# A change to a kernel

A Trainium2 kernel in raw Bass. Each change is traced through the code before it is run; then its result is given, and at the end why.

## The inputs

From the reference program:

~~~python
D_MODEL = 2048
BATCH = 1
SEQ = 512
DEPTH = 1
D_MIX = D_MODEL
NSA_HEADS = 8
NSA_KV_HEADS = 2
NSA_GROUP = NSA_HEADS // NSA_KV_HEADS
NSA_HEAD_DIM = 128
NSA_WIDTH = NSA_HEADS * NSA_HEAD_DIM
NSA_KV_WIDTH = NSA_KV_HEADS * NSA_HEAD_DIM
CMP_BLOCK = 32
CMP_STRIDE = 16
SLC_BLOCK = 64
SLC_TOP_N = 16
WINDOW = 512
SLC_QBLK = 64
WIN_QBLK = 128
RWKV_WIDTH = D_MIX - NSA_WIDTH
RWKV_HEAD_DIM = 64
RWKV_HEADS = RWKV_WIDTH // RWKV_HEAD_DIM
DECAY_LORA = 64
AAA_LORA = 64
SHIFT_COLS = 3 * RWKV_WIDTH + DECAY_LORA + AAA_LORA
NUM_BUCKETS = 32
MAX_DISTANCE = 1024
NORM_EPS = 1e-6
RWKV_GN_EPS = 64e-5
COL_Q = NSA_WIDTH
COL_KV = 6 * NSA_KV_WIDTH
COL_GATE = 3 * NSA_HEADS
COL_ZA = NSA_WIDTH
COL_ZB = RWKV_WIDTH
IN_COLS = COL_Q + COL_KV + COL_GATE + COL_ZA + SHIFT_COLS + COL_ZB
DEPTH_2 = 2
CHUNK = 64
Q_BLOCK = 128
N_MIXERS = 2
EPS = 1e-6
A_HEADS = 16
A_NOPE = 128
A_ROPE = 64
A_QK = A_NOPE + A_ROPE
A_V = 128
A_Q_LORA = 512
A_KV_LORA = 512
A_WIDTH = A_HEADS * A_V
def setup_inputs(seed=0):
    out = dict(first_inputs(seed))
    for name, value in second_inputs(seed + 1).items():
        if name != "x":
            out[name + "_2"] = value
    return out
def setup_inputs(seed=0):
    import zlib
    import numpy as np
    out = dict(_drawn_inputs(seed))
    spreads = {}
    factors = {'cmp_pos_k': 8.0,
     'rwkv_ln_b': 3.672,
     'a_norm_2': 8.0,
     'a_q_norm_2': 8.0,
     'a_kv_norm_2': 8.0,
     'a_q_gain_2': 8.0,
     'a_k_gain_2': 8.0,
     'b_norm_2': 4.89,
     'b_q_gain_2': 8.0,
     'b_k_gain_2': 8.0,
     'b_lambda_q2_2': 36.07,
     'b_lambda_k2_2': 9.693,
     'b_subln_2': 178.058,
     'b_lambda_q1_2': 2.824,
     'b_lambda_k1_2': 5.071}
    for name, (base, spread) in spreads.items():
        noise = np.random.default_rng([zlib.crc32(name.encode()), seed]).standard_normal(out[name].shape)
        drawn = base * np.exp(spread * noise) if base else spread * noise
        out[name] = __import__('jax').numpy.asarray(drawn.astype(out[name].dtype))
    for name, factor in factors.items():
        out[name] = (out[name] * factor).astype(out[name].dtype)
    return out
~~~

## The kernel

This version passes the check below. Parts that the changes do not touch are left out, as marked.

~~~python
from contextlib import ExitStack, contextmanager
import numpy as np
import concourse.bass as bass
from concourse import mybir
F32 = mybir.dt.float32
F32R = mybir.dt.float32r
I32 = mybir.dt.int32
ALU = mybir.AluOpType
ACT = mybir.ActivationFunctionType
AX = mybir.AxisListType.X
P = 128
T = 512
# ... lines 13 to 281 left out
def norm(k, n, gain, src=None, dst=0, add=False, ahead=None, prefetch=None):
# ... lines 283 to 289 left out
    with nc.Block() as block:
# ... lines 291 to 308 left out
        if ahead is not None:
            @block.sync
            def _(sp):
                for i in range(2):
                    j = (k.nt + i) % 2
                    sp.wait_ge(k.w_split, k.nt + i + 1)
                    for to, frm in ahead(k.WRAW[j], i):
# ... lines 316 to 462 left out
def layer1_tiles(st, w):
# ... lines 464 to 478 left out
    first = len(order)
# ... lines 480 to 484 left out
    return order, first
# ... lines 486 to 498 left out
def nsa(k, st, tiles, ntile, res_out):
# ... lines 500 to 531 left out
    h_mm, c_c, s_s, hb, o_mm, o_c = (k.sem("cmp_" + x) for x in ("hidden", "const", "sigmoid", "silu", "out", "copied"))
# ... lines 533 to 556 left out
    with nc.Block() as block:
# ... lines 558 to 725 left out
        def _(act):
# ... lines 727 to 732 left out
            def sigmoid(t):
                kind, c, _ = tiles[t]
                act.wait_ge(st.s_used, 2 * t + 2)
                bank = B[FBK[t % 2]]
                if kind == "gates":
                    A(TM[0:NGATE, :], bank[0:NGATE, :], ACT.Sigmoid).then_inc(a_sig, 1)
                    return
                h = c - ZA0
                if h >= 2:
                    act.wait_ge(s_out, h - 1)
                A(Z[:, h % 2, :], bank[:, :], ACT.Sigmoid).then_inc(a_sig, 1)
# ... lines 744 to 767 left out
            for t in range(SET):
# ... lines 769 to 774 left out
                if t == where[G0]:
                    sigmoid(t)
# ... lines 777 to 779 left out
            for n in range(NALL):
# ... lines 781 to 785 left out
                if t is not None and tiles[t][0] == "za":
                    sigmoid(t)
# ... lines 788 to 792 left out
        def _(dve):
            V = nc.vector
            TTn, STT, TS = V.tensor_tensor, V.scalar_tensor_tensor, V.tensor_scalar
            def evac(t):
                kind, c, _ = tiles[t]
                dve.wait_ge(st.s_used, 2 * t + 2)
                bank = B[FBK[t % 2]][:, :]
                if kind == "cmp":
                    out = KV[t // 2][:, t % 2, :]
                elif kind == "keys":
                    out = KK[:, (c - KS0) // 4, c % 2, :]
                elif kind == "values":
                    n = 2 * ((c - VS0) // 4) + c % 2
                    if n >= 2:
                        dve.wait_ge(v_t, n - 1)
                    out = EV[:, n % 2, :]
                elif kind == "query":
                    h = c - Q0
                    if h >= 2:
                        dve.wait_ge(s_mm, NI * (h - 1))
                    elif h == 0:
                        dve.wait_ge(h_mm, 2)
                    out = Q[:, h % 2, :]
                elif kind == "feature":
                    m = features.index(t)
                    if m >= 2:
                        dve.wait_ge(ev_out[m % 2], 16 * (m // 2))
                    else:
                        dve.wait_ge(v_t, 4)
                    out = EV[:, m % 2, :]
                else:
                    dve.wait_ge(a_sig, sigmoids.index(t) + 1)
                    if kind == "gates":
                        V.tensor_copy(TM[0:NGATE, :], TM[0:NGATE, :]).then_inc(evac_d, 1)
                    else:
                        z = Z[:, (c - ZA0) % 2, :]
                        TTn(z, bank, z, ALU.mult).then_inc(evac_d, 1)
                    return
                V.tensor_copy(out, bank).then_inc(evac_d, 1)
# ... lines 832 to 906 left out
            for t in range(SET):
                for u in (2 * t, 2 * t + 1):
                    st.split_low(dve, u + 3)
                evac(t)
# ... lines 911 to 915 left out
            for n in range(NALL):
# ... lines 917 to 922 left out
                if t is not None:
                    evac(t)
# ... lines 925 to 934 left out
        self.n = {e: len(names) for e, names in order.items()}
        self.next = dict.fromkeys(order, 0)
    def wait(self, eng, i, *steps):
        for s in steps if i >= 0 else ():
            e, name = s.split(".")
            eng.wait_ge(self.sem[e], i * self.n[e] + self.order[e][name])
    def did(self, instruction, e, name):
        assert self.order[e][name] == self.next[e] % self.n[e] + 1, (e, name, self.next[e] % self.n[e])
        self.next[e] += 1
        instruction.then_inc(self.sem[e], 1)
def rwkv(k, st, tiles, first, OU):
    nc, d = k.nc, k.d
    room = Room(k, 8 * T)
    take = room.take
    def chunks(n):
        return take(n * T).rearrange("p (n c f) -> p n c f", n=n, f=CH)
    AR = take(2 * T).rearrange("p (j t) -> p j t", t=T)
    TOK = chunks(5)
    BON2 = [take(T) for _ in range(2)]
    WC2 = [take(NCH) for _ in range(2)]
    TW = take(T)
    W2 = take(P)
    GTI, HB, ST = (take(T).rearrange("p (c f) -> p c f", f=CH) for _ in range(3))
    flat = take(3 * (T + 1))
    IN = flat.rearrange("p (n t) -> p n t", t=T + 1)
    M = take(3 * T).rearrange("p (n t) -> p n t", t=T)
    LW, AS, KK, SQN, L = (take(T) for _ in range(5))
    DT, RB = L, SQN
    EW, EWI, EWP = (flat[:, n * T:(n + 1) * T] for n in range(3))
    X = take(T).rearrange("p (c f) -> p c f", f=CH)
    SQ = take(T)
    VB = SQ
    Z = take(T)
    GB = take(4 * T).rearrange("p (c j f) -> p c j f", j=4, f=CH)
    TT = take(2 * T).rearrange("p (h j c f) -> p h j c f", h=2, j=2, f=CH)
    P1TA = take(2 * T).rearrange("p (c j f) -> p c j f", j=2, f=CH)
    LOT = [x.rearrange("p (c f) -> p c f", f=CH) for x in (take(T), take(T))]
    RQ = take(4 * 2 * TB).rearrange("p (n b e) -> p n b e", n=4, e=2)
    OMK = take(NPAIR)
    QT, Y = take(T), take(T)
    EV = room.tiles(2)
    NL = len(LEVELS)
    C, B = k.c, k.PSB
    DECAY = -float(np.exp(-0.5))
    HC = NCH // 2
    heads, halves, levels = range(2), range(2), range(1, NL)
    A_, B_, K_, V_ = 1, 2, 3, 4
    N = Marks(k, "rwkvp",
              pe=["zw", "za", "ss", "rk", "tV", "tB", "tK", "tA", "bs"],
              act=["sgw", "sga", "sqk", "root", "rb", "ew", "ewi", "ewp", "am", "tokV", "tokB", "tokK", "tokA"],
              dve=["z0", "dr", "mr", "dk", "mk", "dv", "mv", "nmax", "nrec", "scan", "lp", "kn", "ba", "bt", "kp", "kt", "at", "rt", "bo", "wc", "bon"])
    G = Marks(k, "rwkvg", pe=["g0", "g1", "g2", "g3", "lm"], dve=["gb0", "gb1", "gb2", "gb3", "t0a", "tt0a", "t0b"])
    S = Marks(k, "rwkvs",
              pool=[f"lot{l}" for l in levels],
              pe=[f"{x}{h}{l}" for l in levels[:-1] for x in "xt" for h in halves] + ["uv"] + [f"{x}{h}{NL - 1}" for x in "xt" for h in halves] + ["pt0", "pt1", "gt0", "h0", "gt1", "h1", "q", "y"] + [f"s{c}" for c in range(1, NCH - 1)] + ["yf"],
              act=[f"xc{h}{l}" for l in levels for h in halves] + ["uvc", "ptc0", "ptc1"],
              dve=[f"ta{h}{l}" for l in levels for h in halves] + ["gti", "hb", "qt"] + [f"su{c}" for c in range(1, NCH - 1)])
    E = Marks(k, "rwkvy", pe=["cen", "var", "vt"], act=["yy", "sqy", "yc", "vsqrt", "vb", "xh"], dve=["ve", "vrec", "yn", "yb", "yz", "xl"])
    w_in, w_m, w_t, col_zero = k.sem("rwkv_lora_in"), k.sem("rwkv_lora_mixed"), k.sem("rwkv_lora_tanh"), k.sem("rwkv_col_zero")
    ld, z_in = k.sem("rwkv_in"), k.sem("rwkv_z_in")
    s_store = [k.sem(f"rwkv_stored{j}") for j in range(2)]
# ... lines 996 to 1003 stand in the diff
    assert first + PRE + sum(NT) == len(tiles)
    where = {c: t for t, (_, c, _) in enumerate(tiles)}
    sigmoids = [t for t in range(first, len(tiles)) if tiles[t][0] == "zb"]
    def unit(i, j):
        return 2 * (first + PRE + sum(NT[:i])) + j if j < 2 * NT[i] else None
    def tile(i, j):
        return first + PRE + sum(NT[:i]) + j if j < NT[i] else None
    def stored(eng, t):
        m = t - first
        eng.wait_ge(s_store[m % 2], 16 * (m // 2) + 16)
    def blk(b):
        return slice(b * P, (b + 1) * P)
    def rows(e):
        return slice(64 * e, 64 * e + 64)
    def tok(c):
        return slice(c * CH, (c + 1) * CH)
    def lev(n, c=NCH):
        return C("lev", n * CH, (n + 1) * CH).unsqueeze(1).broadcast_to([P, c, CH])
    def eye(c):
        return C("eye").unsqueeze(1).broadcast_to([P, c, CH])
    with nc.Block() as block:
        @block.sync
        def _(sp):
            sp.dma_start(IN[:, 0, 1:T + 1], k.PROJ[WA0, :, :]).then_inc(w_in, 16)
            sp.wait_ge(w_m, 2)
            def load(i):
                N.wait(sp, i - 1, "pe.bs", "dve.wc")
                for c0 in (R0, K0, V0):
                    if where[c0 + i] >= first:
                        stored(sp, where[c0 + i])
                for n, c0 in enumerate((R0, K0, V0)):
                    sp.dma_start(IN[:, n, 1:T + 1], k.PROJ[c0 + i, :, :]).then_inc(ld, 16)
                for e, w in ((0, "rwkv_w2"), (1, "rwkv_a2")):
                    sp.dma_start(W2[rows(e), :], d[w][0, :, i * P:(i + 1) * P]).then_inc(ld, 16)
            def gate(i):
                E.wait(sp, i - 1, "dve.xl")
                if 1 <= i <= NPAIR - KEPT:
                    sp.wait_ge(o_spill, 32 * i)
                stored(sp, where[ZB0 + i])
                sp.dma_start(Z, k.PROJ[ZB0 + i, :, :]).then_inc(z_in, 16)
            def store(t):
                sp.wait_ge(evac_d, t - first + 1)
                m = (t - first) % 2
                sp.dma_start(k.PROJ[tiles[t][1], :, :], EV[:, m, :]).then_inc(s_store[m], 16)
            def spill(i):
                E.wait(sp, i, "dve.xl")
                for x, buf in enumerate((SQ, Z)):
                    sp.dma_start(k.MIXD[x][NPAIR + i, :, :], buf).then_inc(o_spill, 16)
            load(0)
            for u in range(2 * first, 2 * (first + PRE)):
                st.load(sp, u + 4)
                if u % 2 == 0 and u > 2 * first:
                    store(u // 2 - 1)
            store(first + PRE - 1)
            for i in range(NPAIR):
                if i + 1 < NPAIR:
                    load(i + 1)
                for j in range(4):
                    if unit(i, j) is not None:
                        st.load(sp, unit(i, j) + 4)
                    if j == 0 and i and tile(i - 1, 1) is not None:
# ... lines 1065 to 1083 left out
            for m in range(2):
                sp.wait_ge(s_store[m], 16 * ((len(tiles) - first + 1 - m) // 2))
# ... lines 1086 to 1096 left out
        def _(pe):
# ... lines 1098 to 1109 left out
            def piece(i, j):
# ... lines 1111 to 1114 left out
                if u % 2 == 0 and j % 2 == 0 and t > first:
                    pe.wait_ge(evac_d, t - first)
                st.matmuls(pe, u, B[FBK], k.XHT, k.XLT, 8 * (u % 2), u % 2 == 0, u % 2 == 1, j % 2)
            def out_half(n, part):
                i = NPAIR - 1
                if part == 0:
                    if n == 0:
                        pe.wait_ge(xa_back, 32)
                        pe.wait_ge(evac_d, len(tiles) - first)
# ... lines 1124 to 1126 left out
            def ahead(j):
                u = 2 * first + j
                if j % 2 == 0 and j:
                    pe.wait_ge(evac_d, j // 2)
                st.matmuls(pe, u, B[FBK], k.XHT, k.XLT, 8 * (u % 2), u % 2 == 0, u % 2 == 1)
# ... lines 1132 to 1207 left out
            def increments(i):
                for h in halves:
                    S.wait(pe, i, f"act.ptc{h}")
                    if h == 0:
                        S.wait(pe, i, f"dve.ta1{NL - 1}")
                    cs = range(HC * h, HC * h + HC)
                    S.did(each(cs, lambda c, e: mm(B[2][rows(e), tok(c)], P1TA[rows(e), c, 1, :], TOK[rows(e), B_, c, :], start=True, stop=True)), "pe", f"gt{h}")
                    def one(c, e, n):
                        if n:
                            return mm(B[3][rows(e), tok(c)], TOK[rows(e), B_, c, :], P1TA[rows(e), c, 0, :], start=False, stop=True)
                        return mm(B[3][rows(e), tok(c)], TOK[rows(e), K_, c, :], TOK[rows(e), V_, c, :], start=True, stop=False)
                    S.did(both(cs, one), "pe", f"h{h}")
            def outputs(i):
                S.did(each(range(NCH), lambda c, e: mm(B[0][rows(e), tok(c)], P1TA[rows(e), c, 1, :], GB[rows(e), c, 1, :], start=True, stop=True)), "pe", "q")
                E.wait(pe, i - 1, "dve.ve")
                def one(c, e, n):
                    if n:
                        return mm(B[5][rows(e), tok(c)], TOK[rows(e), V_, c, :], GB[rows(e), c, 3, :], start=False, stop=False)
                    return mm(B[5][rows(e), tok(c)], P1TA[rows(e), c, 0, :], GB[rows(e), c, 1, :], start=(c == 0), stop=False)
                S.did(both(range(NCH), one), "pe", "y")
            def state(i, c):
                S.wait(pe, i, "dve.hb" if c == 1 else f"dve.su{c - 1}")
                prev = HB[:, 0, :] if c == 1 else ST[:, c, :]
                S.did(each((c,), lambda c, e: mm(B[1][rows(e), 0:CH], GTI[rows(e), c, :], prev[rows(e), :], start=True, stop=True)), "pe", f"s{c}")
            def from_state(i):
                S.wait(pe, i, "dve.qt", f"dve.su{NCH - 2}")
                def one(c, e):
                    st = HB[rows(e), 0, :] if c == 1 else ST[rows(e), c, :]
                    return mm(B[5][rows(e), tok(c)], st, QT[rows(e), tok(c)], start=False, stop=(c == NCH - 1))
                S.did(each(range(1, NCH), one), "pe", "yf")
            def centred(i):
                E.wait(pe, i, "act.yy")
                if i + 1 < NPAIR:
                    N.wait(pe, i + 1, "dve.bon")
                else:
                    S.wait(pe, i, "act.uvc")
                E.did(mm(B[7][:, :], C("cen"), Y, start=True, stop=True), "pe", "cen")
            def variances(i):
                E.wait(pe, i, "act.sqy")
                for b in range(TB):
                    last = mm(B[5][:, 2 * b:2 * b + 2], SQ[:, blk(b)], C("cmask"), start=True, stop=True)
                E.did(last, "pe", "var")
            def out_roots(i):
                E.wait(pe, i, "act.vb")
                if i + 2 < NPAIR:
                    N.wait(pe, i + 2, "dve.nmax")
                E.wait(pe, i - 1, "dve.yn")
                for b in range(TB):
                    last = nc.tensor.transpose(B[6][:, blk(b)], VB[:, blk(b)], C("ident"))
                E.did(last, "pe", "vt")
            ahead(1)
            decays(0, 0)
            ahead(2)
            decays(0, 1)
            key_sums(0)
            ahead(3)
            key_roots(0)
            ahead(4)
            values_turned(0)
            bs_turned(0)
            ks_turned(0)
# ... lines 1269 to 1279 stand in the diff
                piece(i, 1)
                for l in levels:
                    products(i, l)
                    if l > 1:
                        piece(i, l)
                    if not more and l in (2, 4):
                        out_half(0, l // 2 - 1)
                    sums(i, l)
                    if l == 4:
                        value_scores(i)
                    if l == 1 and tail:
                        centred(i - 1)
                    if l in (2, 3) and more:
                        decays(i + 1, l - 2)
                    if l == 3 and tail:
                        variances(i - 1)
                    if l == 4 and more:
                        key_sums(i + 1)
                solved(i)
                piece(i, 6)
                increments(i)
                outputs(i)
                state(i, 1)
                if tail:
                    out_roots(i - 1)
                if more:
                    key_roots(i + 1)
                state(i, 2)
                if more:
                    values_turned(i + 1)
                state(i, 3)
                state(i, 4)
                if more:
                    bs_turned(i + 1)
                state(i, 5)
                state(i, 6)
                piece(i, 7)
                if more:
                    ks_turned(i + 1)
                    as_turned(i + 1)
                from_state(i)
                if more:
                    bonus_sums(i + 1)
                    for g in range(4):
                        gram(i + 1, g)
                    lower(i + 1)
            out_half(1, 0)
            centred(NPAIR - 1)
            out_half(1, 1)
            variances(NPAIR - 1)
            out_half(2, 0)
            out_roots(NPAIR - 1)
            out_half(2, 1)
            for part in range(2):
                out_half(3, part)
        @block.scalar
        def _(act):
            A = nc.scalar.activation
            act.wait_ge(w_m, 2)
            A(TW[0:64, :], TW[0:64, :], ACT.Tanh).then_inc(w_t, 1)
            def gates(i, e):
# ... lines 1341 to 1351 left out
            def sigmoid(t):
                if t is None or tiles[t][0] != "zb":
                    return
                m = t - first
                act.wait_ge(st.s_used, 2 * t + 2)
                if m >= 2:
                    act.wait_ge(s_store[m % 2], 16 * (m // 2))
                A(EV[:, m % 2, :], B[FBK][:, :], ACT.Sigmoid).then_inc(a_sig, 1)
# ... lines 1360 to 1363 left out
                N.did(A(SQN, M[:, 1, :], ACT.Square, scale=k.prm("k_k", i)), "act", "sqk")
            def root(i):
                N.wait(act, i, "dve.nmax")
                N.did(A(RQ[:, 1, :, :], RQ[:, 0, :, :], ACT.Sqrt), "act", "root")
            def wide(ap):
                return ap.unsqueeze(3).broadcast_to([P, TB, 2, CH])
            def spread(i):
                N.wait(act, i, "dve.nrec", "pe.ss")
                N.did(A(RB.rearrange("p (b e f) -> p b e f", b=TB, e=2), wide(RQ[:, 0, :, :]), ACT.Copy), "act", "rb")
            def exps(i):
                N.wait(act, i, "dve.lp")
                N.did(A(EW, L, ACT.Exp, scale=DECAY), "act", "ew")
                N.did(A(EWI, L, ACT.Exp, scale=-DECAY), "act", "ewi")
                N.did(A(EWP, EWP, ACT.Exp, scale=DECAY), "act", "ewp")
                N.wait(act, i, "act.ewi", "act.sga")
                N.did(A(L, AS, ACT.Identity, scale=k.prm("k_a", i), bias=OMK[:, i:i + 1]), "act", "am")
            def token_major(i, n, x):
                N.wait(act, i, "pe.t" + x)
                S.wait(act, i - 1, "pe.y")
                N.did(A(TOK[:, n, :, :], B[6 if x in "AB" else 7][:, :].rearrange("p (c f) -> p c f", f=CH), ACT.Copy), "act", "tok" + x)
            def out_copy(i):
                S.wait(act, i, "pe.yf")
                E.wait(act, i - 1, "act.xh", "dve.xl")
                E.did(A(Y, B[5][:, :], ACT.Copy), "act", "yy")
            def out_squares(i):
                E.wait(act, i, "pe.cen")
                E.wait(act, i - 1, "pe.vt")
                if 1 <= i <= NPAIR - KEPT:
                    act.wait_ge(o_spill, 32 * i)
                E.did(A(SQ, B[7][:, :], ACT.Square), "act", "sqy")
                E.did(A(Y, B[7][:, :], ACT.Copy), "act", "yc")
            def out_root(i):
                E.wait(act, i, "dve.ve")
                E.did(A(RQ[:, 3, :, :], RQ[:, 2, :, :], ACT.Sqrt), "act", "vsqrt")
            def out_spread(i):
                E.wait(act, i, "dve.vrec", "pe.var")
                E.did(A(VB.rearrange("p (b e f) -> p b e f", b=TB, e=2), wide(RQ[:, 2, :, :]), ACT.Copy), "act", "vb")
            def high(i):
                E.wait(act, i, "dve.yz")
                if i < NPAIR - KEPT:
                    E.wait(act, i, "pe.vt")
                    x = r32(SQ)
                else:
                    act.wait_ge(st.s_used, NU)
                    x = k.XH[:, i + NPAIR, :]
                E.did(A(x, Y, ACT.Copy), "act", "xh")
            def ahead(j):
                st.split_high(act, 2 * first + j + 3)
            ahead(0)
            gates(0, 0)
            ahead(1)
            gates(0, 1)
            squares(0)
            ahead(2)
            root(0)
            spread(0)
            ahead(3)
            exps(0)
            token_major(0, V_, "V")
            ahead(4)
            token_major(0, B_, "B")
# ... lines 1425 to 1433 stand in the diff
                    out_copy(i - 1)
                for l in levels:
                    for h in halves:
                        S.wait(act, i, f"pe.x{h}{l}")
                        if l == 1:
                            S.wait(act, i - 1, f"pe.t{h}{NL - 1}")
                        S.did(A(X[:, HC * h:HC * h + HC, :], B[h][:, 0:HC * CH].rearrange("p (c f) -> p c f", f=CH), ACT.Copy), "act", f"xc{h}{l}")
                    if l in (1, 2, 4):
                        split(i, l // 2)
                    if l == 2 and not more:
                        st.split_high(act, W0 + 3)
                    if l == 2 and tail:
                        out_squares(i - 1)
                    if l in (3, 4) and more:
                        gates(i + 1, l - 3)
                    if l == 3:
                        sigmoid(tile(i, 0))
                    if l == 4 and more:
                        squares(i + 1)
                S.wait(act, i, "pe.uv")
                S.wait(act, i - 1, "pe.pt1")
                S.did(A(TOK[:, 0, :, :], B[7][:, :].rearrange("p (c f) -> p c f", f=CH), ACT.Copy), "act", "uvc")
                if tail:
                    out_root(i - 1)
                if more:
                    root(i + 1)
                for h in halves:
                    S.wait(act, i, f"pe.pt{h}")
                    S.wait(act, i - 1, "pe.y")
                    S.did(A(P1TA[:, HC * h:HC * h + HC, :, :], B[h][:, :].rearrange("p (c j f) -> p c j f", j=2, f=CH), ACT.Copy), "act", f"ptc{h}")
                split(i, 3)
                if tail:
                    out_spread(i - 1)
                if more:
                    spread(i + 1)
                    exps(i + 1)
                    token_major(i + 1, V_, "V")
                if tail:
                    high(i - 1)
                if more:
                    token_major(i + 1, B_, "B")
                    token_major(i + 1, K_, "K")
                    token_major(i + 1, A_, "A")
                sigmoid(tile(i, 1))
            i = NPAIR - 1
            out_copy(i)
            out_squares(i)
            out_root(i)
            out_spread(i)
            st.split_high(act, W0 + 4)
            high(i)
            st.split_high(act, W0 + 5)
        @block.vector
        def _(dve):
            V = nc.vector
            TTn, STT, TS = V.tensor_tensor, V.scalar_tensor_tensor, V.tensor_scalar
            V.memset(IN[:, 0, 0:1], 0.0).then_inc(col_zero, 1)
            dve.wait_ge(w_in, 16)
            dve.wait_ge(col_zero, 1)
            TTn(M[:, 0, :], IN[:, 0, 0:T], IN[:, 0, 1:T + 1], ALU.subtract).then_inc(w_m, 1)
            dve.wait_ge(w_m, 1)
# ... lines 1495 to 1598 left out
                E.did(TS(RQ[:, 2, :, :], B[5][:, 0:2 * TB].rearrange("p (b e) -> p b e", e=2), 1.0 / 64, GN_EPS, ALU.mult, ALU.add), "dve", "ve")
            def out_recip(i):
                E.wait(dve, i, "act.vsqrt")
                E.did(V.reciprocal(RQ[:, 2, :, :], RQ[:, 3, :, :]), "dve", "vrec")
            def out_normed(i):
                E.wait(dve, i, "pe.vt")
                E.did(STT(out=Y, in0=Y, scalar=k.prm("ln_w", i), in1=B[6][:, :], op0=ALU.mult, op1=ALU.mult), "dve", "yn")
            def out_bonus(i):
                E.wait(dve, i, "dve.yn")
                E.did(STT(out=Y, in0=Y, scalar=k.prm("ln_b", i), in1=BON2[i % 2], op0=ALU.add, op1=ALU.add), "dve", "yb")
            def out_gated(i):
                E.wait(dve, i, "dve.yb")
                dve.wait_ge(z_in, i * 16 + 16)
                E.did(TTn(Y, Y, Z, ALU.mult), "dve", "yz")
            def low(i):
                E.wait(dve, i, "act.xh")
                hi, lo = (SQ, r32(Z)) if i < NPAIR - KEPT else (f32(k.XH[:, i + NPAIR, :]), k.XL[:, i + NPAIR, :])
                E.did(TTn(lo, Y, hi, ALU.subtract), "dve", "xl")
            def split(i, j):
                if unit(i, j) is not None:
                    st.split_low(dve, unit(i, j) + 3)
            def evac(t):
                if t is None:
                    return
                m = t - first
                dve.wait_ge(st.s_used, 2 * t + 2)
                ev, bank = EV[:, m % 2, :], B[FBK][:, :]
                if tiles[t][0] == "zb":
                    dve.wait_ge(a_sig, sigmoids.index(t) + 1)
                    TTn(ev, bank, ev, ALU.mult).then_inc(evac_d, 1)
                else:
                    if m >= 2:
                        dve.wait_ge(s_store[m % 2], 16 * (m // 2))
                    V.tensor_copy(ev, bank).then_inc(evac_d, 1)
            def ahead(j):
                st.split_low(dve, 2 * first + j + 3)
            ahead(0)
            zero(0)
            mixed(0, 0)
            mixed(0, 1)
            ahead(1)
            mixed(0, 2)
            evac(first)
            ahead(2)
            key_means(0)
            key_recip(0)
            ahead(3)
            scan(0)
            evac(first + 1)
            unit_keys(0)
            rates(0)
            scaled_keys(0)
            ahead(4)
            decayed_keys(0)
            removals(0)
            ahead(5)
            queries(0)
            bonus(0)
            evac(first + 2)
            put_bonus(0)
            gram(0)
# ... lines 1660 to 1665 stand in the diff
                    level(i, 0, l)
                    if more and l == 2:
                        zero(i + 1)
                    if more and l == 5:
                        key_means(i + 1)
                    level(i, 1, l)
                    if l in (1, 2, 4):
                        split(i, l // 2)
                    if l == 2 and not more:
                        st.split_low(dve, W0 + 3)
                    if more and l in (2, 3, 4):
                        mixed(i + 1, l - 2)
                    if l == 3:
                        evac(tile(i, 0))
                    if tail and l == 4:
                        out_means(i - 1)
                if tail:
                    out_recip(i - 1)
                if more:
                    key_recip(i + 1)
                    scan(i + 1)
                state_inputs(i)
                split(i, 3)
                state(i, 1)
                if tail:
                    out_normed(i - 1)
                state(i, 2)
                if more:
                    unit_keys(i + 1)
                if tail:
                    out_bonus(i - 1)
                state(i, 3)
                if more:
                    rates(i + 1)
                state(i, 4)
                if tail:
                    out_gated(i - 1)
                if more:
                    scaled_keys(i + 1)
                state(i, 5)
                if more:
                    decayed_keys(i + 1)
                    removals(i + 1)
                state(i, 6)
                if more:
                    queries(i + 1)
                    bonus(i + 1)
                if tail:
                    low(i - 1)
                evac(tile(i, 1))
                if more:
                    put_bonus(i + 1)
                    gram(i + 1)
            i = NPAIR - 1
            out_means(i)
            out_recip(i)
            st.split_low(dve, W0 + 4)
            out_normed(i)
            out_bonus(i)
            out_gated(i)
            low(i)
# ... lines 1727 to 1790 left out
def mixed_out(k, st, OU, angles):
# ... lines 1792 to 1797 left out
    def ahead(n):
        a = OU[n - 1, 1] + 4 if n else W0 + 6
        return range(a, OU[n, 1] + 4)
    with nc.Block() as block:
# ... lines 1802 to 1816 left out
        def _(act):
            for n in range(KT):
                for u in ahead(n):
# ... lines 1820 to 1836 left out
        def _(dve):
            for n in range(KT):
                for u in ahead(n):
# ... lines 1840 to 1887 left out
def latent(k, st, units, res_out):
# ... lines 1889 to 1943 left out
    a_evac, a_sig, a_sq, a_sum, a_mean, a_root, a_rec, a_norm, a_hi, a_lo = (k.sem("lat_" + x) for x in (
        "evacuated", "sigmoid", "squares", "summed", "mean", "root", "recip", "normed", "hi", "lo"))
# ... lines 1946 to 1966 left out
    with nc.Block() as block:
# ... lines 1968 to 2234 left out
        def _(act):
# ... lines 2236 to 2288 left out
            def sigmoid(t):
                g = t - KPE_TILE - 1
                act.wait_ge(a_evac, t + 1)
                if g >= 2:
                    act.wait_ge(a_gate, g - 1)
                A(SG[g % 2], GT[:, g % 2, :], ACT.Sigmoid).then_inc(a_sig, 1)
# ... lines 2295 to 2324 left out
            for t in range(2, AT):
# ... lines 2326 to 2332 left out
                elif t > KPE_TILE:
                    sigmoid(t)
# ... lines 2335 to 2392 left out
        def _(dve):
# ... lines 2394 to 2486 left out
            def evac(t):
                g = t - KPE_TILE - 1
                st.used(dve, AU[t, 1])
                if g >= 2:
                    dve.wait_ge(ev_out[g % 2], 16 * (g // 2))
                out = RAW[:, t, :] if g < -1 else KPR if g < 0 else GT[:, g % 2, :]
                TTn(out, bank_of(t)[:, :], RSA, ALU.mult).then_inc(a_evac, 1)
# ... lines 2494 to 2567 left out
            for t in range(2, AT):
                for h in halves:
                    st.split_low(dve, AU[t, h] + 3)
                if t == 2:
                    evac(0)
                    evac(1)
                if t > KPE_TILE + 1:
                    gated(t - 1)
                evac(t)
# ... lines 2577 to 2645 left out
def layer3(k, st, units, carry):
# ... lines 2647 to 2690 left out
    v_bias, v_max, v_nmax, v_rec, v_pa, v_prob, v_evac, v_rqr, v_rqx, v_dg, v_key, v_osr, v_o, v_oz, v_lo, v_lam, v_gate, v_rs = (s("d_dve_" + x) for x in (
        "biased", "max", "scaled_max", "recips", "first", "probs", "evacuated", "q_recip", "q_factor", "diag", "keys", "out_recip", "out", "out_gated", "out_low", "lambda", "gated", "norm"))
    a_kroot, a_exp, a_pt, a_sq, a_root, a_rs, a_sig, a_os, a_oroot, a_hi, a_lam, a_oc = (s("d_act_" + x) for x in (
        "key_roots", "exps", "pt", "squares", "roots", "norm", "sigmoid", "out_squares", "out_root", "out_high", "lambda", "out_copied"))
# ... lines 2695 to 2710 left out
    with nc.Block() as block:
# ... lines 2712 to 2915 left out
        def _(act):
# ... lines 2917 to 2948 left out
            def sigmoid(p, j):
                act.wait_ge(v_evac, evacs(p, 6 + j))
                if p:
                    act.wait_ge(v_gate, 2 * p + j - 1)
                Ac(SG[:, j, :], Z[p % 2][:, j, :], ACT.Sigmoid).then_inc(a_sig, 1)
# ... lines 2954 to 2981 left out
            for p in range(BH):
                a, b, m = p - 1, p - 2, U0 + 16 * p + 3
                st.split_high(act, m)
                if p:
                    sigmoid(p - 1, 1)
# ... lines 2987 to 3028 left out
                sigmoid(p, 0)
# ... lines 3030 to 3033 left out
            sigmoid(a, 1)
# ... lines 3035 to 3063 left out
        def _(dve):
# ... lines 3065 to 3076 left out
            def distances():
                npos = [0]
                def do(ins):
                    npos[0] += 1
                    ins.then_inc(pos_s, 1)
                    dve.wait_ge(pos_s, npos[0])
                dve.wait_ge(pos_in, 32)
                do(V.tensor_copy(PF, PI))
                do(V.tensor_copy(PQF, PQI))
                do(TS(CI, PI, 6, None, ALU.arith_shift_right))
                do(TS(CQI, PQI, 6, None, ALU.arith_shift_right))
                do(V.tensor_copy(CF, CI))
                do(V.tensor_copy(CQF, CQI))
                for tb in range(TB):
                    do(TS(DM[:, tb, :], PF, PQF[:, tb:tb + 1], None, ALU.subtract))
                    do(TS(ANG, DM[:, tb, :], -1.0, None, ALU.mult))
                    do(TTn(DM[:, tb, :], DM[:, tb, :], ANG, ALU.max))
                    do(TS(ANG, CF, CQF[:, tb:tb + 1], BIG, ALU.is_gt, ALU.mult))
                    do(TTn(DM[:, tb, :], DM[:, tb, :], ANG, ALU.add))
# ... lines 3096 to 3103 left out
            def evac(p, i):
                c = i % 2
                if i in (4, 5):
                    dve.wait_ge(p_v, 2 * p + c + 1)
                    if p >= 2:
                        dve.wait_ge(p_values, 2 * (p - 1))
                    for j in HALF:
                        b = 2 * c + j
                        last = TS(VT[p % 2][:, b, :], FB[c][:, 2 * P * j:2 * P * j + 2 * P], RC[:, b:b + 1], None, ALU.mult)
                    last.then_inc(v_evac, 1)
                    return
                st.used(dve, U0 + 2 * (8 * p + i) + 1)
                if i < 4:
                    if p >= 2:
                        dve.wait_ge(p_scores, NS * (p - 1))
                    out = (QN, KN)[i // 2][p % 2][:, c, :]
                else:
                    out = Z[p % 2][:, c, :]
                TTn(out, FB[c][:, :], RB, ALU.mult).then_inc(v_evac, 1)
# ... lines 3123 to 3137 left out
                    dve.wait_ge(v_bias, 2 * g + c + 1)
                    V.tensor_reduce(MX[:, j + c:j + c + 1], S_[:, g % 3, c, :], AX, ALU.max, negate=True).then_inc(v_max, 1)
                dve.wait_ge(v_max, 2 * g + 2)
                TS(MX[:, 6 + j:8 + j], MX[:, j:j + 2], slope(a), None, ALU.mult).then_inc(v_nmax, 1)
            def difference(a, u):
                g = nth(a, u)
                j = 2 * (g % 3)
                dve.wait_ge(a_exp, 2 * g + 2)
                V.reciprocal(MX[:, 18 + j:20 + j], MX[:, 12 + j:14 + j]).then_inc(v_rec, 1)
                dve.wait_ge(v_rec, 2 * g + 1)
                TTn(MX[:, 24 + j:25 + j], MX[:, 19 + j:20 + j], LM[:, 5:6], ALU.mult).then_inc(v_rec, 1)
                x = S_[:, g % 3, 0, :]
                TS(x, x, MX[:, 18 + j:19 + j], None, ALU.mult).then_inc(v_pa, 1)
                dve.wait_ge(v_rec, 2 * g + 2)
                dve.wait_ge(v_pa, g + 1)
                STT(out=x, in0=S_[:, g % 3, 1, :], scalar=MX[:, 24 + j:25 + j], in1=x, op0=ALU.mult, op1=ALU.add).then_inc(v_prob, 1)
            def factors(p):
                dve.wait_ge(a_root, p + 1)
                V.reciprocal(RQM[:, 0:NS], RQM[:, 0:NS]).then_inc(v_rqr, 1)
                dve.wait_ge(v_rqr, p + 1)
                TS(RQ[p % 2], RQM[:, 0:NS], HD ** -0.5 / slope(p), None, ALU.mult).then_inc(v_rqx, 1)
            def key_recip(p, c):
                dve.wait_ge(a_kroot, 2 * p + c + 1)
                V.reciprocal(SQ[:, c, :], SQ[:, c, :]).then_inc(v_dg, 1)
            def keys(p):
                for c in HALF:
                    dve.wait_ge(v_dg, 2 * p + c + 1)
                    x = KN[p % 2][:, c, :]
                    STT(out=x, in0=x, scalar=LM[:, 7:8], in1=SQ[:, c, :], op0=ALU.mult, op1=ALU.mult).then_inc(v_key, 1)
            def output(b):
                dve.wait_ge(a_oroot, b + 1)
                V.reciprocal(RS, RS).then_inc(v_osr, 1)
                dve.wait_ge(v_osr, b + 1)
                dve.wait_ge(v_gate, 2 * b + 2)
                for j in HALF:
                    STT(out=TM[:, j, :], in0=ob(b)[j][:, :], scalar=k.prm("subln", j), in1=RS, op0=ALU.mult, op1=ALU.mult).then_inc(v_o, 1)
                for j in HALF:
                    dve.wait_ge(v_o, 2 * b + j + 1)
                    STT(out=TM[:, j, :], in0=TM[:, j, :], scalar=1.0 - LAM_INIT, in1=Z[b % 2][:, j, :], op0=ALU.mult, op1=ALU.mult).then_inc(v_oz, 1)
            def low(b):
                for j in HALF:
                    dve.wait_ge(a_hi, 2 * b + j + 1)
                    if b >= BH - 2:
                        TTn(XL[2 * b + j], TM[:, j, :], f32(XH[2 * b + j]), ALU.subtract).then_inc(v_lo, 1)
                    else:
                        TTn(r32(HL[:, 2 + j, :]), TM[:, j, :], HL[:, j, :], ALU.subtract).then_inc(v_lo, 1)
            def out_evac(n):
                st.used(dve, OU[n, 1])
                dve.wait_ge(rt_in[n % 4], 16 * (n // 4) + 16)
                if n >= 2:
                    dve.wait_ge(p_ot, n - 1)
                TTn(OT[n % 2], OUB[n % NFIRST][:, :], RT[n % 4], ALU.add).then_inc(v_evac, 1)
            row_norm()
            for p in range(BH):
                a, b, m = p - 1, p - 2, U0 + 16 * p + 3
                st.split_low(dve, m)
                if p:
                    evac(p - 1, 7)
                    gate(p - 1, 0)
                if a >= 0:
                    bias(a, 0)
# ... lines 3199 to 3206 stand in the diff
                    lam()
                st.split_low(dve, m + 3)
                st.split_low(dve, m + 4)
                evac(p, 1)
                if a >= 0:
                    bias(a, 1)
                    difference(a, 1)
                st.split_low(dve, m + 5)
                st.split_low(dve, m + 6)
                evac(p, 2)
# ... lines 3217 to 3222 stand in the diff
                st.split_low(dve, m + 9)
                if b >= 0:
                    output(b)
                st.split_low(dve, m + 10)
                if b >= 0:
                    low(b)
                st.split_low(dve, m + 11)
                evac(p, 4)
                evac(p, 5)
                st.split_low(dve, m + 12)
                if a >= 0:
                    bias(a, 3)
                factors(p)
                if a >= 0:
                    difference(a, 3)
                st.split_low(dve, m + 13)
                key_recip(p, 0)
                st.split_low(dve, m + 14)
                evac(p, 6)
                key_recip(p, 1)
                keys(p)
                st.split_low(dve, m + 15)
            a, b = BH - 1, BH - 2
            evac(a, 7)
            gate(a, 0)
            bias(a, 0)
            difference(a, 0)
            gate(a, 1)
            bias(a, 1)
            difference(a, 1)
            bias(a, 2)
            bias(a, 3)
            difference(a, 2)
            difference(a, 3)
            m = U0 + NPU
            st.split_low(dve, m + 3)
            output(b)
            low(b)
            for u in (4, 5):
                st.split_low(dve, m + u)
            output(a)
            st.split_low(dve, m + 6)
            low(a)
            for u in (7, 8):
                st.split_low(dve, m + u)
            for n in range(KT):
                if n >= NFIRST:
                    st.split_low(dve, m + 2 * n + 4)
                out_evac(n)
                st.split_low(dve, m + (NFIRST + 4 + n if n < NFIRST else 2 * n + 5))
def build(nc, dram, stop=None):
    with ExitStack() as ctx:
        k = Kernel(nc, ctx, dram)
        setup(k)
        with k.weights():
            layers(k, dram, stop)
def layers(k, dram, stop):
    st = Stream(k, "w")
    tiles, first = layer1_tiles(st, dram["w_in"][0, :, :])
    mixed_units = first_out_units(st, dram["w_out"][0, :, :])
    units = latent_units(st, dram["a_w_in_2"][0, :, :], dram["a_w_q_up_2"][0, :, :], dram["a_w_kv_up_2"][0, :, :], dram["a_w_out_2"][0, :, :])
    last = diff_units(st, dram["b_w_in_2"][0, :, :], dram["b_w_out_2"][0, :, :])
    with k.scope():
        res_out = k.sem("l1_res_out")
        norm(k, KT, "pre_g", prefetch=(st, res_out))
        with k.scope():
            nsa(k, st, tiles, first, res_out)
        with k.scope():
            rwkv(k, st, tiles, first, mixed_units)
# ... lines 3292 to 3303 left out
def kernel(**inputs):
# ... lines 3305 to 3310 left out
    dram = {n: nc.dram_tensor(n, a.shape, mybir.dt.from_np(a.dtype), kind="ExternalInput").ap() for n, a in arrays.items()}
    dram["out"] = nc.dram_tensor("out", (1, T, D), F32, kind="ExternalOutput").ap()
# ... lines 3313 to 3315 left out
~~~

## The check

Each version is built for the chip and then run in the instruction-level simulator with its race detector on. The run must end, and the outputs must be finite and agree with the reference within bounds. A version can fail by a data race, a semaphore race, a deadlock, NaN or inf, wrong values, a read of memory that it has not written, or a refusal by the build. The simulator fills memory that was never written with NaN and refuses most reads of bytes that still belong to an earlier tile.

## Change 1, to the kernel above

~~~diff
--- before.py
+++ after.py
@@ -996,8 +996,8 @@
     evac_d, a_sig, o_spill, x_back, xa_back = (k.sem("rwkv_" + x) for x in ("evacuated", "sigmoid", "spilled", "x_back", "xa_back"))
     FBK = 4
     KEPT = 3
-    NT = [2, 2, 2, 2, 2, 2, 1, 0]
-    PRE = 4
+    NT = [2, 2, 2, 2, 2, 1, 1, 0]
+    PRE = 5
     NU = 2 * len(tiles)
     W0 = NU
     OUTB = out_banks(k)
@@ -1269,11 +1269,12 @@
             ahead(5)
             as_turned(0)
             bonus_sums(0)
+            ahead(6)
             for g in range(4):
                 gram(0, g)
             lower(0)
-            ahead(6)
-            ahead(7)
+            for j in range(7, 2 * PRE):
+                ahead(j)
             for i in range(NPAIR):
                 more, tail = i + 1 < NPAIR, i > 0
                 piece(i, 0)
@@ -1425,9 +1426,10 @@
             ahead(5)
             token_major(0, K_, "K")
             token_major(0, A_, "A")
-            ahead(6)
-            ahead(7)
-            sigmoid(first + 3)
+            for t in range(3, PRE):
+                ahead(2 * t)
+                ahead(2 * t + 1)
+                sigmoid(first + t)
             for i in range(NPAIR):
                 more, tail = i + 1 < NPAIR, i > 0
                 if tail:
@@ -1660,6 +1662,10 @@
             ahead(6)
             ahead(7)
             evac(first + 3)
+            for t in range(first + 4, first + PRE):
+                ahead(2 * (t - first))
+                ahead(2 * (t - first) + 1)
+                evac(t)
             for i in range(NPAIR):
                 more, tail = i + 1 < NPAIR, i > 0
                 for l in levels:
@@ -3199,8 +3205,6 @@
                     difference(a, 0)
                     gate(p - 1, 1)
                 st.split_low(dve, m + 1)
-                if p == 0:
-                    distances()
                 st.split_low(dve, m + 2)
                 evac(p, 0)
                 if p == 0:
@@ -3217,6 +3221,8 @@
                 st.split_low(dve, m + 7)
                 st.split_low(dve, m + 8)
                 evac(p, 3)
+                if p == 0:
+                    distances()
                 if a >= 0:
                     bias(a, 2)
                     difference(a, 2)
~~~

### Trace

**Step 1, the hunks.**
- Hunk 1: `NT` becomes `[2,2,2,2,2,1,1,0]` and `PRE` becomes 5. It shifts `unit`, `tile`, the stream units, and the EV slot and `s_store` index used in each pair.
- Hunk 2 (PE): `ahead(6)` moves before `gram(0)`, then `ahead(7..9)` run. It touches bank 4, `evac_d` and the split weights.
- Hunk 3 (ACT): `ahead(6..9)`, with `sigmoid(first+3)` and `sigmoid(first+4)`.
- Hunk 4 (DVE): adds `ahead(8)`, `ahead(9)` and `evac(first+4)`.
- Hunks 5 and 6 (layer 3, DVE): `distances()` at p = 0 moves from before `evac(0,0)` to after `evac(0,3)`. It touches PF, PQF, CI, CQI, CF, CQF, ANG, DM and `pos_s`.

**Step 2, totals.** The assert is `first + PRE + sum(NT) == len(tiles)`. Old: 4 + 13 = 17. New: 5 + 12 = 17. It holds. Tile offsets at the start of pairs 0..7 were 4, 6, 8, 10, 12, 14, 16, 17 and are now 5, 7, 9, 11, 13, 15, 16, 17. No tile is produced later than before.

**Step 3, are stream units continuous on every engine?** All relative to 2·first.
- SP: the first loop covers u = 0..9 with `st.load(sp, u + 4)`, so units 4..13. Then `unit(0,0)` = 10 loads 14.
- DVE: `ahead(j)` splits j + 3, and j = 0..9 reaches 12. `split(0,0)` takes 13.
- ACT: its loop is `range(3, 5)`, giving `ahead(6), (7), (8), (9)`, hence 9..12. The next is 13.
- PE: 6, then `range(7, 10)`, then `piece(0, 0)` on unit 10.
- Pair 5: units 30, 31. Pair 6: units 32, 33. The last split is 36 = NU + 2, and `W0 + 3` follows at pair 7. No unit is skipped or doubled.

**Step 4, can PE `ahead(6)` hang before `gram(0)`?** It waits `evac_d >= 3`, which is `evac(first + 2)` on DVE. That stands after `bonus(0)` and before `put_bonus(0)` and DVE `gram(0)`, and needs `s_used >= 2t+2`, meaning units 4 and 5, which PE issued in `ahead(4)` and `ahead(5)`. Unit 6 itself was split in `ahead(3)` on both engines. DVE meets nothing that needs PE's gram before the third evacuation. The bodies of `bonus` and the stream waits are left out, but PE's `bonus_sums(0)` still precedes the moved call. The wait is met.

**Step 5, can `ahead(8)` hang?** PE waits `evac_d >= 4`. DVE `evac(first+3)` needs units 6 and 7, and `a_sig` if the tile is zb. ACT calls `sigmoid(first+3)` before its own `ahead(8)`. Unit 8 was split in `ahead(5)`, unit 9 in `ahead(6)`. For tile first+4, ACT's `sigmoid` waits `s_used` for units 8 and 9, both issued by PE before `piece(0,0)`. `piece(0,0)` waits `evac_d >= 5`, incremented by `evac(first+4)` ahead of DVE's pair loop. DVE's `gram(0)` sits before its `ahead(6)`, while PE issues its gram before `ahead(7)`. No circle appears.

**Step 6, bank 4.** Does an early tile in bank 4 meet gram's output? The banks of `gram` and `lower` are left out. In the kernel as printed, `piece(i, 7)` finishes a tile in bank 4 and PE goes straight to `bonus_sums(i+1)` and `gram(i+1)`, with the tile's evacuation possibly pending. The same occupancy is what `ahead(6)` adds for pair 0. Printed users take banks 0, 1, 2, 3, 5, 6 and 7. ACT's sigmoid and the DVE product on bank 4 are ordered by `a_sig`, and the next tile's first matmul by `evac_d`. The printed lines show no clash.

**Step 7, EV slots and stores.** m = 4 uses slot 0 and waits `s_store[0] >= 32`, so stores 0 and 2. SP issues `store(first+2)` at u = 6, `store(first+3)` at u = 8 and `store(first+4)` after the loop. Store 2 needs `evac_d >= 3`, already due. Middle: pair 2 has m = 9, 10. Late: m = 15 is `tile(5,0)` and needs store 13, `tile(4,0)`. m = 16 is `tile(6,0)` and needs store 14, which is `tile(4,1)`, issued in pair 5 at j == 0. Each later store on a parity follows an evacuation that waited for the earlier one, so two DMAs never share a count in flight. The final waits are 16·9 and 16·8, matching nine even and eight odd m.

**Step 8, does `load(i+1)` wait for a store issued after it?** `load(i+1)` opens pair i, while `store(tile(i-1,1))` comes later at j == 0. The largest store already issued was 2i+2 and is now 2i+3 (i = 1..4). At i = 5 it goes from 12 to 13, at i = 6 from 14 to 15, and at i = 0 from 3 to 4. Every bound grows, so a required store that preceded the load still does. The store line for `tile(i,0)` lies in the omitted 1065 to 1083. Pair 6 already ran with one tile, so that form with `tile(i,1)` None is exercised.

**Step 9, pair 5 with one tile.** Its pieces 0..3 use units 30 and 31, done by l = 3, where `evac(tile(5,0))` and `sigmoid` sit. `tile(5,1)` is None: `evac` and `sigmoid` return at once. `piece(6,0)` waits `evac_d >= 16`, which is m = 15's evacuation. `high(5)` runs in pair 6 with `act.wait_ge(st.s_used, NU)`. Unit 33 finishes at l = 3 of that pair, so XH is overwritten only after the last use.

**Step 10, `distances()`.** Who reads DM first? `bias(a, ...)` with a = p − 1, so p = 1 at the earliest, and DVE still finishes `distances()` in p = 0. `do` waits on `pos_s` after every instruction, so its chain is ordered internally. `pos_in >= 32` is a DMA wait satisfied independently. Could other engines starve? ACT and PE get `evac(0,0..3)` earlier, and DVE splits m+1..m+8 no longer stand behind it. Splits m+9 onward and `evac(0,4)` do. No printed wait outside `distances` names `pos_s`.

**Step 11, scratch aliasing.** Are PI, PF, CI, CF or ANG laid over bytes used once `evac(0,0..3)` have signalled? Those evacuations write QN[0] and KN[0], and ACT's squares may follow into SQ. The allocation lines 2647 to 2710 are left out, so this stays unproved either way. S_, VT and Z are not written by the printed DVE lines until after the new place: VT by `evac(0,4)`, Z by `evac(0,6)`, and S_ in p = 1. Scratch there would be safe.

**Step 12, weighing.** The schedule shift in `rwkv` is consistent across SP, PE, ACT and DVE, with every store bound loosened. The riskiest new access is the overwrite of EV slot 0 by tile first+4, closed by `s_store[m % 2], 16 * (m // 2)` with m = 4. The remaining doubt is the unseen placement of the distance scratch, where a data race would be the likely form. A pass is forecast.

Verdict before the run: it passes the check (chance of passing: 76 in 100).

### Result

The version passed the check. It also gave the right result on a Trainium2 chip.

## Why change 1 passed

A near version deadlocked:

~~~text
DeadlockException: Deadlock detected!
simulate(): machine quiescent with 12 timeline(s) still parked — deadlock:
  Core 0: DVE waits for ACT, ACT waits for PE, PE waits for DVE.
  Core 0: DVE is stuck at I-13355 (TensorTensor, kernel.py:1630): rwkv_sigmoid (Sem157) is 0 and must be >= 1. ACT I-12546 (Activation, kernel.py:1360) would add 1, but comes 3 instructions after I-12543, where ACT is stuck; 7 more instructions would add to it.
  Core 0: ACT is stuck at I-12543 (Activation, kernel.py:406): w_w_used (Sem134) is 98 and must be >= 99. PE I-7126 (Matmult, kernel.py:423) would add 1, but comes 24 instructions after I-7102, where PE is stuck; 291 more instructions would add to it.
[cut]
~~~

From that version to this one:

~~~diff
--- before.py
+++ after.py
@@ -1427,8 +1427,8 @@
             token_major(0, K_, "K")
             token_major(0, A_, "A")
-            for j in range(6, 2 * PRE):
-                ahead(j)
-            for t in range(first + 3, first + PRE):
-                sigmoid(t)
+            for t in range(3, PRE):
+                ahead(2 * t)
+                ahead(2 * t + 1)
+                sigmoid(first + t)
             for i in range(NPAIR):
                 more, tail = i + 1 < NPAIR, i > 0
~~~

The riskiest place is where ACT's `sigmoid(first + t)` stands among its weight splits. On PE, `ahead(8)` waits `evac_d` >= 4, the increment of `evac(first + 3)`. The one sigmoid that the earlier kernel calls before its pair loop is `sigmoid(first + 3)`, so that tile is likely the first `zb` one. Its evacuation then waits `a_sig` >= 1.

The near version ran all of ACT's `ahead(6)` to `ahead(9)` before any sigmoid. Its message closes the circle:
- DVE waits for `rwkv_sigmoid` >= 1.
- ACT is stuck with `w_w_used` at 98, needing 99, three instructions before the sigmoid.
- PE, which would give the 99th, waits for DVE.

ACT is likely in `ahead(9)`, since `sigmoid` puts two waits before its activation. That split would need unit 8 used, and PE cannot start unit 8 before the fourth evacuation. The body of `split_high` is not printed.

Here `for t in range(3, PRE)` puts `sigmoid(first + 3)` after `ahead(7)` and before `ahead(8)`. It waits only for units 6 and 7 and a store already due. The deciding rule comes from the code's order and the message: a sigmoid must precede any split that needs a unit gated by that tile's evacuation.

The trace in hindsight. Step 5 decided it: "ACT calls `sigmoid(first+3)` before its own `ahead(8)`" is exactly the order in which the near version differs. It did not ask whether ACT's split itself waits for PE's use of a unit, which the message shows; step 12 ranked the EV slot above it.

Step 10 is false in "DVE splits m+1..m+8 no longer stand behind it": `st.split_low(dve, m + 1)` already stood before `distances()`, so the range is m+2 to m+8.

Step 6 is false in "PE goes straight to `bonus_sums(i+1)` and `gram(i+1)`": after `piece(i, 7)` the code runs `ks_turned(i + 1)`, `as_turned(i + 1)` and `from_state(i)` first. No evacuation wait is printed between them, so the tile may still be pending when gram starts.

Step 6 rested on left-out gram banks, step 8 on a left-out store line, step 10 on the left-out body of `bias`, and step 11 on left-out allocations. The pass settles these doubts for the simulator, and the right result on the chip agrees.

To carry over. When more stream tiles are moved into a prologue, check on each engine that the work an evacuation needs stands before any weight split that needs a unit PE will only start after that evacuation.
